# Transformer block: recurrent and windowed attention, then product-key expert feed-forward layer

A Trainium2 kernel in Tile, and a series of changes to it. Each change is traced through the code, then its result is given.

After the mixer, the kernel selects experts per token and evaluates the feed-forward layer densely for tokens 128 to 511 and by row gathers for the first 128. A token loop of 96 trips builds one-hot tiles on the Vector engine, multiplies them on PE into per-expert gates, copies these through `gst` and stores them to the DRAM tensors `gd` in 12 chunks of 32 tokens, the last chunk partly after the loop. The generator `up_steps` advances between trips and computes activations for 64 expert blocks, 22 kept in `ring` and 42 spilled to `kept`. The last loop loads value rows and gates, forms weighted activations and accumulates 128 blocks in six PSUM banks. Code order holds per listed engine inside each `manual_schedule`, and slot releases order the reuse of memory between pools.

## The inputs

The reference program's inputs, by name, type and shape:

~~~text
x: float32 [1, 512, 1024]
ln1_g: float32 [1, 1024]
w_in: float32 [1, 1024, 2464]
b_attn: float32 [1, 768]
mu_shift: float32 [1, 1696]
w0: float32 [1, 512]
w_up: float32 [1, 32, 512]
a0: float32 [1, 512]
a_up: float32 [1, 32, 512]
g_up: float32 [1, 96, 512]
k_k: float32 [1, 512]
k_a: float32 [1, 512]
r_k: float32 [1, 8, 64]
lnx_w: float32 [1, 512]
lnx_b: float32 [1, 512]
attn_sinks: float32 [1, 8]
attn_norm_g: float32 [1, 512]
w_out: float32 [1, 1024, 1024]
ln2_g: float32 [1, 1024]
peer_wq: float32 [1, 1024, 2048]
peer_subkeys: float32 [1, 8, 2, 128, 128]
peer_u: float32 [1, 16384, 1024]
peer_v: float32 [1, 16384, 1024]
lnf_g: float32 [1024]
~~~

## The kernel

This version passes the check below. Parts that the changes do not touch are left out, as marked.

~~~python
import math
from contextlib import ExitStack
import concourse.bass as bass
import concourse.tile as tile
from concourse import mybir
F32 = mybir.dt.float32
F32R = mybir.dt.float32r
BF = mybir.dt.bfloat16
I32 = mybir.dt.int32
U32 = mybir.dt.uint32
AF = mybir.ActivationFunctionType
OP = mybir.AluOpType
AX = mybir.AxisListType
PSUM = bass.MemoryType.PSUM
S = 512
D = 1024
KD = D // 128
NT = S // 128
NB = 128
TOPK = 16
RMS_EPS = 1e-6
LNX_EPS = 64e-5
NEG = -1e30
LOWEST = -3.0e38
DECAY = -math.exp(-0.5)
C_LN1 = 0
C_MU = 8
C_BATT = 22
C_A0 = 28
C_KK = 32
C_KA = 36
C_RK = 40
C_LNW = 44
C_LNB = 48
C_ANG = 52
C_LN2 = 56
NVEC = 64
WS = [31, 34, 22, 48]
AHEAD = 2
LASTG = 120
ND = 384
CH0 = 512 - ND
NCAND = [min(16, 16 // (a + 1)) for a in range(16)]
OFFS = [sum(NCAND[:a]) for a in range(16)]
NC_ = sum(NCAND)
UPS1 = [0, 1, 0, 0] + [2] * 12
UPST = [3] * 8
BEHIND = 10
RING = 22
NSPILL = 42
SPILL = [RING + (i * (128 - RING)) // NSPILL for i in range(NSPILL)]
AHEAD_UP = list(range(RING)) + SPILL
EARLY = 44
def peer_block_kernel(tc, A, out, dbg=None, stop=None):
    with ExitStack() as ctx:
        _emit(ctx, tc, A, out, dbg or {}, stop)
def _emit(ctx, tc, A, out, dbg, stop):
    nc = tc.nc
    V, SC, PE, GP, SY = nc.vector, nc.scalar, nc.tensor, nc.gpsimd, nc.sync
    mm = PE.matmul
    consts = ctx.enter_context(tc.tile_pool(name="consts", bufs=1))
    keep = ctx.enter_context(tc.tile_pool(name="keep", bufs=1))
    def right(name, bufs=1):
        st = ExitStack()
        return st, st.enter_context(tc.tile_pool(name=name, bufs=bufs, side="right", reuse_waits="tile"))
    xst, xp = right("xp")
    xT = xp.tile([128, KD, S], F32, name="xT")
    for k in range(KD):
        SY.dma_start(xT[:, k, :], A["xT"][:, k, :])
    vec = consts.tile([128, NVEC], F32, name="vec")
    SY.dma_start(vec, A["vec"])
    sink = consts.tile([128, 8], F32, name="sink")
    SY.dma_start(sink, A["sink"])
    def vcol(c):
        return vec[:, c:c + 1]
    ones = consts.tile([128, 128], F32, name="ones")
    GP.memset(ones, 1.0)
    ident = consts.tile([128, 128], F32, name="ident")
    GP.affine_select(out=ident, in_=ones[:, :128], pattern=[[1, 128]], compare_op=OP.is_equal,
                     fill=0.0, base=0, channel_multiplier=-1)
    incl = consts.tile([128, 128], F32, name="incl")
    GP.affine_select(out=incl, in_=ones[:, :128], pattern=[[1, 128]], compare_op=OP.is_ge,
                     fill=0.0, base=0, channel_multiplier=-1)
    GP.memset(incl[0:64, 64:128], 0.0)
    gmask = consts.tile([128, 128], F32, name="gmask")
    for p in range(2):
        rows = slice(64 * p, 64 * p + 64)
        GP.affine_select(out=gmask[rows, 0:64], in_=ones[rows, :64], pattern=[[1, 64]],
                         compare_op=OP.is_gt, fill=0.0, base=0, channel_multiplier=-1)
        GP.affine_select(out=gmask[rows, 64:128], in_=ones[rows, :64], pattern=[[1, 64]],
                         compare_op=OP.is_ge, fill=0.0, base=0, channel_multiplier=-1)
    hind = consts.tile([128, 2], F32, name="hind")
    GP.memset(hind, 0.0)
    GP.memset(hind[0:64, 0:1], 1.0)
    GP.memset(hind[64:128, 1:2], 1.0)
    bones = consts.tile([128, 128], F32, name="bones")
    V.tensor_copy(bones[:, 0:64], hind[:, 0:1].to_broadcast([128, 64]))
    V.tensor_copy(bones[:, 64:128], hind[:, 1:2].to_broadcast([128, 64]))
    lmask = consts.tile([128, 5, 32], F32, name="lmask")
    id32 = consts.tile([128, 32], F32, name="id32")
    for q in range(4):
        rows = slice(32 * q, 32 * q + 32)
        GP.affine_select(out=id32[rows], in_=ones[rows, :32], pattern=[[1, 32]],
                         compare_op=OP.is_equal, fill=0.0, base=0, channel_multiplier=-1)
    for lv in range(5):
        b = 1 << lv
# ... lines 107 to 117 left out
    c_ = consts.tile([128, 64], F32, name="c_")
# ... lines 119 to 128 left out
    def split(dst_hi, dst_lo, src, hi_eng=None, lo_eng=None):
        (hi_eng or SC.copy)(dst_hi, src)
        (lo_eng or V).tensor_tensor(out=dst_lo, in0=src, in1=dst_hi.bitcast(F32), op=OP.subtract)
    def mm3(*args, **kw):
        for _ in mm3_(*args, **kw):
            pass
    def mm3_(ps, whi, wlo, ahi, alo, m=128):
        for k in range(KD):
            mm(ps, whi[k][:, :m], ahi[:, k], start=k == 0, stop=False)
            mm(ps, whi[k][:, :m], alo[:, k], start=False, stop=False)
            mm(ps, wlo[k][:, :m], ahi[:, k], start=False, stop=k == KD - 1)
            yield
    def hl(name):
        return (keep.tile([128, KD, S], F32R, name=name + "hi", tag="hi"),
                keep.tile([128, KD, S], F32R, name=name + "lo", tag="lo"))
    front = ExitStack()
    work = front.enter_context(tc.tile_pool(name="work", bufs=2))
    wst = front.enter_context(tc.tile_pool(name="wst", bufs=2))
    ps = front.enter_context(tc.tile_pool(name="ps", bufs=1, space=PSUM))
    def pt(tag, name, shape=(128, 512)):
        return ps.tile(list(shape), F32, name=name, tag=tag, bufs=2)
    def rsqrt(dst, src, w, scale=1.0, add=0.0, floor=None):
        t_ = work.tile([128, 3, w], F32, name="rsq", tag=f"rsq{w}")
# ... lines 152 to 162 left out
    def rms(pool, n, width, name, add_eng):
        acc = pool.tile([128, S], F32, name=name + "acc")
        rs = consts.tile([128, NT], F32, name=name + "rs")
        def take(k, src):
            if k == 0:
                SC.activation(acc, src, AF.Square)
                return
            sq = pool.tile([128, S], F32, name=name + "sq", tag="rsq", bufs=3)
            SC.activation(sq, src, AF.Square)
            (V if k == n - 1 else add_eng).tensor_tensor(out=acc, in0=acc, in1=sq, op=OP.add)
        def scale():
            pss = pt("att", name + "ss", (128, NT))
            for t in range(NT):
                mm(pss[:, t:t + 1], acc[:, t * 128:(t + 1) * 128], ones[:, 0:1], start=True, stop=True)
            rsqrt(rs, pss, NT, 1.0 / width, RMS_EPS)
            return rs
        def spread():
            pb = pt("att", name + "b")
            for t in range(NT):
                mm(pb[:, t * 128:(t + 1) * 128], rs[:, t:t + 1].to_broadcast([128, 128]), ident,
                   start=True, stop=True)
            return pb
# ... lines 185 to 190 left out
    rb = xp.tile([128, S], F32, name="rb")
    SC.copy(rb, pb)
    hhi, hlo = hl("h")
    for k in range(KD):
        h = xp.tile([128, S], F32, name="h", tag="h", bufs=3)
# ... lines 196 to 198 left out
    def weave(a, na, b, nb):
        i = j = 0
        while a or b:
            if a and (not b or i * nb <= j * na):
                i += 1
                if next(a, self_) is self_:
                    a = None
            else:
                j += 1
                if next(b, self_) is self_:
                    b = None
    self_ = object()
    def load_w(src, name="w"):
        his, los = [], []
        for hf in range(2):
            ks = slice(4 * hf, 4 * hf + 4)
            w = wst.tile([128, 4, 128], F32, name=name, tag="w", bufs=3)
            SY.dma_start(w, src[:, ks])
            whi = wst.tile([128, 4, 128], F32R, name=name + "h", tag="wh", bufs=4)
            wlo = wst.tile([128, 4, 128], F32R, name=name + "l", tag="wl", bufs=4)
            split(whi, wlo, w)
            his += [whi[:, k] for k in range(4)]
            los += [wlo[:, k] for k in range(4)]
        return his, los
    def proj(i, m=128):
        whi, wlo = load_w(A["w_in"][i])
        p = pt("proj", "pj")
        yield from mm3_(p[:m], whi, wlo, hhi, hlo, m=m)
        return p[:m]
    def shifted(i, dst, pool, m=128):
        p = yield from proj(i, m)
        pr = pool.tile([128, S + 1], F32, name="pr", tag="pr", bufs=1)
        GP.memset(pr[:m, 0:1], 0.0)
        SC.copy(pr[:m, 1:S + 1], p)
        pm = pool.tile([128, S], F32, name="pm", tag="pm", bufs=1)
        SC.activation(pm[:m], p, AF.Identity, scale=omu[:m, i:i + 1])
        V.scalar_tensor_tensor(dst, pr[:m, 0:S], vec[:m, C_MU + i:C_MU + i + 1], pm[:m],
                               op0=OP.mult, op1=OP.add)
    mix = ExitStack()
    rwk = mix.enter_context(tc.tile_pool(name="rwk", bufs=1))
    pst, prep = right("prep")
    aup = prep.tile([128, S], F32, name="aup", tag="aup")
    SY.dma_start(aup, A["aup"])
    wup = prep.tile([128, S], F32, name="wup", tag="t1")
    SY.dma_start(wup, A["wup"])
    la = prep.tile([128, S], F32, name="la", tag="la")
    ld = [prep.tile([128, S], F32, name=f"ld{t}", tag=f"ld{t}") for t in range(NT)]
    def lora():
        yield from shifted(0, la, prep)
        lw = prep.tile([128, S], F32, name="lw", tag="t2")
        SC.activation(lw, la, AF.Tanh)
        GP.memset(lw[64:96, :], 1.0)
        for t in range(NT):
            p = pt("chain", "pld")
            mm(p, lw[:, t * 128:(t + 1) * 128], wup, start=True, stop=True)
            SC.activation(ld[t], p, AF.Tanh, scale=0.5)
            V.tensor_scalar(ld[t], ld[t], 0.5, 0.5, op0=OP.mult, op1=OP.add)
            yield
    SAV = rwk.tile([128, 4, 8, 2, 64], F32, name="SAV")
    DC = rwk.tile([128, 8, 4], F32, name="DC")
    ARs, BVs, gRs, BKs, TFs = [], [], [], [], []
    def c8(x):
        return x.rearrange("p (c t) -> p c t", t=64)
    ops = {}
    def prepare(j):
        k = prep.tile([128, S], F32, name="k", tag="k", bufs=2)
        yield from shifted(2 + 3 * j + 1, k, prep)
        kk = rwk.tile([128, S], F32, name=f"kk{j}")
        SC.activation(kk, k, AF.Identity, scale=vcol(C_KK + j))
        sq = prep.tile([128, S], F32, name="ksq", tag="t1")
# ... lines 269 to 272 left out
        kn = work.tile([128, NT, 2], F32, name="kn", tag="kn")
# ... lines 274 to 281 left out
        r = prep.tile([128, S], F32, name="r", tag="r", bufs=1)
        yield from shifted(2 + 3 * j, r, prep)
        v = prep.tile([128, S], F32, name="v", tag="v", bufs=2)
# ... lines 285 to 288 left out
        B = prep.tile([128, S], F32, name="B", tag="B", bufs=2)
        SC.activation(B, pa, AF.Tanh, scale=0.5, bias=ha0[:, j:j + 1])
        kf = prep.tile([128, S], F32, name="kf", tag="t2")
# ... lines 292 to 298 left out
        E = prep.tile([128, 8, 65], F32, name="E", tag="E", bufs=1)
        GP.memset(E[:, :, 0:1], 1.0)
        SC.activation(E[:, :, 1:65], c8(pl), AF.Exp, scale=DECAY)
        Ei = prep.tile([128, S], F32, name="Ei", tag="Ei", bufs=1)
        SC.activation(Ei, pl, AF.Exp, scale=-DECAY)
        GP.tensor_copy(DC[:, :, j:j + 1], E[:, :, 64:65])
        AR = rwk.tile([128, 8, 128], F32, name=f"AR{j}")
# ... lines 306 to 317 left out
    def products(j):
        k, v, B, AR = ops.pop(j)
        gA = prep.tile([128, 8, 2, 64], F32, name="gA", tag="gA", bufs=1)
        gR = rwk.tile([128, 8, 2, 64], F32, name=f"gR{j}")
# ... lines 322 to 347 left out
        BK = rwk.tile([128, 8, 2, 64], F32, name=f"BK{j}")
# ... lines 349 to 367 left out
        def t32(dst, src):
            V.transpose(dst.rearrange("p g t -> p (g t)"), src.rearrange("p g t -> p (g t)"))
        LC = prep.tile(G32, F32, name="LC", tag="LC")
# ... lines 371 to 374 left out
        TT = prep.tile(G32, F32, name="TT", tag="TT", bufs=2)
        V.tensor_tensor(out=TT, in0=LC, in1=lmask[:, 0, None, :].to_broadcast(G32), op=OP.mult)
        V.tensor_tensor(out=TT, in0=TT, in1=id32[:, None, :].to_broadcast(G32), op=OP.add)
        for lv in range(1, 5):
            Lb = prep.tile(G32, F32, name="Lb", tag="Lb")
            GP.tensor_tensor(out=Lb, in0=LC, in1=lmask[:, lv, None, :].to_broadcast(G32), op=OP.mult)
            Tn = prep.tile(G32, F32, name="Tn", tag="Tn", bufs=2)
# ... lines 382 to 388 left out
            Q = prep.tile(G32, F32, name="Q", tag="Q", bufs=1)
# ... lines 390 to 397 left out
            T2 = prep.tile(G32, F32, name="TT2", tag="TT", bufs=2)
            V.tensor_tensor(out=T2, in0=TT, in1=pq, op=OP.add)
            yield
            TT = T2
        Tn = prep.tile(G32, F32, name="Tn", tag="Tn", bufs=2)
        t32(Tn, TT)
        TF = rwk.tile([128, 8, 64], F32, name=f"TF{j}")
# ... lines 405 to 415 left out
        Q = prep.tile(G32, F32, name="Q", tag="Q", bufs=1)
# ... lines 417 to 433 left out
    def attention_columns():
        kP = late["kP"] = [prep.tile([128, S], F32, name=f"kP{kv}", tag=("aup", "r")[kv]) for kv in range(2)]
        GP.memset(kP[0][64:128], 0.0)
        GP.memset(kP[1][0:64], 0.0)
        gup = late["gup"] = prep.tile([128, S], F32, name="gup", tag="la")
        sg = late["sg"] = prep.tile([96, S], F32, name="sg", tag="Ei")
        vt = late["vt"] = prep.tile([128, NT, 128], F32, name="vt", tag="t2")
        SY.dma_start(gup, A["gup"])
        for j in range(4):
            p = yield from proj(14 + j)
            q = prep.tile([128, S], F32, name=f"q{j}", tag=f"ld{j}")
# ... lines 445 to 451 left out
        vA = prep.tile([128, S], F32, name="vA", tag="t1")
# ... lines 453 to 470 left out
    def group_norm(t):
# ... lines 472 to 476 left out
        sq = prep.tile([128, 4, 128], F32, name="ysq", tag="E")
# ... lines 478 to 482 left out
        vr = work.tile([128, 4, 2], F32, name="vr", tag="vr")
# ... lines 484 to 500 left out
    chk = mix.enter_context(tc.tile_pool(name="chk", bufs=2))
    def recurrence():
        Z = None
        for t in range(NT):
            yT = chk.tile([128, 4, 128], F32, name="yT", tag="yT", bufs=3)
            for c in (2 * t, 2 * t + 1):
                if c:
# ... lines 508 to 512 left out
                    X = chk.tile([128, 4, 64], F32, name="X", tag="X")
# ... lines 514 to 544 left out
                if c < 7:
                    Zn = chk.tile([128, 4, 64], F32, name="Z", tag="Z")
# ... lines 547 to 552 left out
                    Z = Zn
# ... lines 554 to 558 left out
    band = prep.tile([128, 256], F32, name="band", tag="LC")
# ... lines 560 to 564 left out
    def window(t):
        w0 = 0 if t else 128
        return slice(t * 128, (t + 1) * 128), w0, w0 // 128
    def scores(t, jj):
        tk, w0, b0 = window(t)
        ks = slice((t - 1) * 128 + w0, (t + 1) * 128)
        W = 256 - w0
        hs = sink.rearrange("p (k j) -> p k j", k=2)[:, :, 2 * jj:2 * jj + 2]
        Ps = prep.tile([128, 2, 2, 256], F32, name="Ps", tag=("gA", "Ps0", "Ps1")[(2 * t + jj) % 3])
# ... lines 574 to 581 left out
        st = work.tile([128, 4, 2, 2], F32, name="st", tag="st", bufs=4)
# ... lines 583 to 602 left out
    def outs(t, jj, Ps):
        tk, w0, b0 = window(t)
        if jj == 0:
            oTs[t] = prep.tile([128, 4, 128], F32, name="oT", tag="v", bufs=2)
        oT = oTs[t]
        for e in range(2):
            j = 2 * jj + e
            pT = pt("tinv", "pT", (128, 2, 2, 128))
            for kv in range(2):
                for b in range(b0, 2):
                    PE.transpose(pT[:, kv, b, :], Ps[:, kv, e, b * 128:(b + 1) * 128], ident)
            PT = prep.tile([128, 2, 2, 128], F32, name="PT", tag="k", bufs=2)
            SC.copy(PT[:, :, b0:], pT[:, :, b0:])
            po = pt("tinv", "po", (128, 128))
            for b in range(b0, 2):
                for kv in range(2):
                    mm(po[64 * kv:64 * kv + 64], vt[:, t - 1 + b, 64 * kv:64 * kv + 64], PT[:, kv, b, :],
                       start=b == b0, stop=b == 1)
            SC.copy(oT[:, j, :], po)
            yield
    def out_norm(t):
        tk = window(t)[0]
        oT = oTs.pop(t)
        sq = prep.tile([128, 4, 128], F32, name="osq", tag="B", bufs=2)
        SC.activation(sq, oT, AF.Square)
# ... lines 628 to 630 left out
        vr = work.tile([128, 1], F32, name="vro", tag="vro")
        rsqrt(vr, pvr, 1, 1.0 / 512, RMS_EPS)
        yield
        prs = pt("att", "pro", (128, 128))
        mm(prs, vr.to_broadcast([128, 128]), ident, start=True, stop=True)
        for j in range(4):
            V.scalar_tensor_tensor(oT[:, j, :], oT[:, j, :], vcol(C_ANG + j), prs, op0=OP.mult, op1=OP.mult)
# ... lines 638 to 641 left out
    def attention():
        for n in range(8 + AHEAD):
            if n < 8:
                yield from scores(*parts[n])
            if n >= AHEAD:
                m = n - AHEAD
                t, jj = parts[m]
                yield from outs(t, jj, Pss.pop(parts[m]))
                if m % 2 and m > 2:
                    yield from out_norm(t - 1)
                if m == 7:
                    yield from out_norm(t)
    for _ in recurrence():
        pass
    for _ in attention():
        pass
    pst.close()
    mix.close()
    mpst, mp = right("mp")
    x2 = mp.tile([128, NT, D], F32, name="x2")
    h2g = mp.tile([128, D], F32, name="h2g")
    ln2r = mp.tile([128, D], F32, name="ln2r", tag="lnr")
    SY.dma_start(ln2r, A["ln2r"])
    iota = mp.tile([128, 128], F32, name="iota")
    GP.iota(iota, pattern=[[1, 128]], base=0, channel_multiplier=0, allow_small_or_imprecise_dtypes=True)
    pust, pool_u = right("pu", 2)
    acts = {}
    us = {}
    def up_load(b):
        u = pool_u.tile([128, KD, 128], F32, name="u", tag="u", bufs=4)
        SY.dma_start(u, A["uT"][b])
        us[b] = u
    def up_split(b):
        uh = pool_u.tile([128, KD, 128], F32R, name="uh", tag="uh")
        ul = pool_u.tile([128, KD, 128], F32R, name="ul", tag="ul")
        split(uh, ul, us.pop(b), lo_eng=GP if 0 < b < 20 else V)
        us[b] = uh, ul
    wqs = {}
    def wq_load(hc):
        if hc < 16:
            if hc < 2:
                wqs[hc] = pool_u.tile([128, KD, 128], F32, name="wq", tag="u", bufs=4)
            else:
                wqs[hc] = tk.tile([128, KD, 128], F32, name="wq", tag="wq", bufs=2)
            SY.dma_start(wqs[hc], A["wq"][hc])
    def wq_split(hc):
        if hc < 16:
            pool, c = (pool_u, "u") if hc < 2 else (tk, "wq")
            whi = pool.tile([128, KD, 128], F32R, name="wqh", tag=c + "h", bufs=2)
            wlo = pool.tile([128, KD, 128], F32R, name="wql", tag=c + "l", bufs=2)
            split(whi, wlo, wqs[hc], lo_eng=GP)
            wqs[hc] = whi, wlo
    x2st, x2p = right("x2p")
    xT = x2p.tile([128, KD, S], F32, name="x2T")
    SY.dma_start(xT, A["xT"])
    take, scale, spread = rms(x2p, KD, D, "n2", GP)
    for i in range(KD):
        whi, wlo = load_w(A["w_out"][i])
        p = pt(("proj", "chain")[i % 2], "pj")
        for _ in mm3_(p, whi, wlo, yhi, ylo):
            pass
        V.tensor_tensor(out=xT[:, i, :], in0=xT[:, i, :], in1=p, op=OP.add)
        if i:
# ... lines 705 to 713 left out
    if stop == "x2":
        for j in range(KD):
            SY.dma_start(dbg["y"][:, j, :], yhi[:, j, :].bitcast(F32))
        SY.dma_start(dbg["x2"], xT)
        x2st.close()
        pust.close()
        mpst.close()
        front.close()
        return
    pe_ = ExitStack()
    pe_.enter_context(tc.manual_schedule(engines={mybir.EngineType.PE}))
    rs2 = scale()
    for k in range(KD):
        p = pt("tinv", "px2", (128, NT, 128))
        for t in range(NT):
            PE.transpose(p[:, t, :], xT[:, k, t * 128:(t + 1) * 128], ident)
        SC.copy(x2[:, :, k * 128:(k + 1) * 128], p)
        if k == 2:
            pb = spread()
    pe_.close()
    hhi, hlo = hl("h2")
    for k in range(KD):
        h = x2p.tile([128, S], F32, name="h2", tag="h2", bufs=4)
        V.scalar_tensor_tensor(h, xT[:, k, :], vcol(C_LN2 + k), pb, op0=OP.mult, op1=OP.mult)
        split(hhi[:, k, :], hlo[:, k, :], h, lo_eng=GP if k % 3 else V)
    front.close()
    x2st.close()
    main = ExitStack()
    ring = main.enter_context(tc.tile_pool(name="ring", bufs=1, reuse_waits="tile"))
    psA = main.enter_context(tc.tile_pool(name="psA", bufs=1, space=PSUM, reuse_waits="tile"))
    tkst = ExitStack()
    pss_ = ExitStack()
    psT = pss_.enter_context(tc.tile_pool(name="psT", bufs=1, space=PSUM, reuse_waits="tile"))
    def up_product(b):
        uh, ul = us.pop(b)
        p = psA.tile([128, ND], F32, name="pA", tag="pA", bufs=2)
        for i, _ in enumerate(mm3_(p, [uh[:, k] for k in range(KD)], [ul[:, k] for k in range(KD)],
                                   hhi[:, :, CH0:], hlo[:, :, CH0:])):
            if i % 4 == 3:
                yield
        us[b] = p
    kept = {b: nc.dram_tensor(f"acts{b}", (128, ND), F32, kind="Internal").ap() for b in SPILL}
    def up_act(b, now=True):
        if now:
            a = acts[b] = ring.tile([128, ND], F32, name="act", tag="act", bufs=RING)
        else:
            a = ring.tile([128, ND], F32, name="actd", tag="actd", bufs=2)
        SC.activation(a, us.pop(b), AF.Gelu)
        if not now:
            SC.dma_start(kept[b], a)
    def act_back(b):
        acts[b] = ring.tile([128, ND], F32, name="act", tag="act", bufs=RING)
        SY.dma_start(acts[b], kept[b])
    def up_steps():
        B = AHEAD_UP
        up_load(2)
        up_split(0)
        for n, b in enumerate(B):
            if n + 3 < len(B):
                up_load(B[n + 3])
            if n + 1 < len(B):
                up_split(B[n + 1])
            for i, _ in enumerate(up_product(b)):
                if i == 0 and n:
                    up_act(B[n - 1], n - 1 < RING)
                yield
        up_act(B[-1], False)
    sst, selp = right("selp")
    sg_ = selp.tile([128, 3, NT, 8, TOPK], F32, name="sg_")
    tk = tkst.enter_context(tc.tile_pool(name="tk", bufs=1, side="right", reuse_waits="tile"))
    subk = tk.tile([128, 16, 128], F32, name="subk")
    SY.dma_start(subk, A["subk"])
    offs = tk.tile([128, 2, 15], F32, name="offs")
    for a in range(1, 16):
# ... lines 788 to 790 left out
    def top(rows):
        for v_, _, x in rows:
            V.max(v_[:, 0:8], x)
        for v_, i_, x in rows:
            V.max_index(i_[:, 0:8], v_[:, 0:8], x)
        for v_, _, x in rows:
            V.match_replace(x, v_[:, 0:8], x, LOWEST)
        for v_, _, x in rows:
            V.max(v_[:, 8:16], x)
        for v_, i_, x in rows:
            V.max_index(i_[:, 8:16], v_[:, 8:16], x)
    def choose(h0, tv, ti):
        E_ = GP if h0 < 6 else V
        fi = tk.tile([128, 2, 8, TOPK], F32, name="fi", tag="fi", bufs=2)
        V.tensor_copy(fi, ti)
        df = tk.tile([128, 2, 8, 15], F32, name="df", tag="df", bufs=2)
        E_.tensor_tensor(out=df, in0=fi[:, :, :, 1:16], in1=fi[:, :, :, 0:15], op=OP.subtract)
        E_.tensor_tensor(out=df[:, 0], in0=df[:, 0], in1=offs[:, 1, None, :].to_broadcast([128, 8, 15]), op=OP.add)
        cand = tk.tile([128, 8, NC_], F32, name="cand", tag="cand", bufs=2)
        s1, s2 = tv[:, 0], tv[:, 1]
        for a in range(8):
            n = NCAND[a]
            E_.tensor_tensor(out=cand[:, :, OFFS[a]:OFFS[a] + n], in0=s1[:, :, a:a + 1].to_broadcast([128, 8, n]),
                             in1=s2[:, :, 0:n], op=OP.add)
        E_.tensor_tensor(out=cand[:, :, OFFS[8]:], in0=s1[:, :, 8:16], in1=s2[:, :, 0:1].to_broadcast([128, 8, 8]),
                         op=OP.add)
        yield
        bv_ = tk.tile([128, 8, TOPK], F32, name="bv", tag="bv", bufs=2)
        bp = tk.tile([128, 8, TOPK], U32, name="bp", tag="bp", bufs=2)
# ... lines 820 to 824 left out
        gs = tk.tile([128, 8], F32, name="gs", tag="gs", bufs=2)
        ex = tk.tile([128, 8, TOPK], F32, name="ex", tag="ex", bufs=2)
        V.tensor_tensor(out=ex, in0=bv_, in1=bv_[:, :, 0:1].to_broadcast([128, 8, TOPK]), op=OP.subtract)
        if h0 == 6:
            SC.activation(ex, ex, AF.Exp)
        pf = tk.tile([128, 8, TOPK], F32, name="pf", tag="pf", bufs=2)
        V.tensor_copy(pf, bp)
        ro = tk.tile([128, 8, TOPK], F32, name="ro", tag="ro", bufs=2)
        rn = tk.tile([128, 8, TOPK], U32, name="rn", tag="rn", bufs=2)
        def pick(src, steps, base, dst):
            ges = []
            for hh in range(2):
                hs = slice(4 * hh, 4 * hh + 4)
                ge = tk.tile(B815, F32, name="ge", tag="ge", bufs=2)
# ... lines 839 to 861 left out
        HT = [128, 2, NT, TOPK]
        def by_tile(i):
            return sg_[:, i, :, h0:h0 + 2, :].rearrange("p t h s -> p h t s")
        def by_head(x):
            return x.rearrange("p (h t) s -> p h t s", t=NT)
# ... lines 867 to 871 left out
    ET = mybir.EngineType
    mst = ExitStack()
    mst.enter_context(tc.manual_schedule(engines={ET.Pool, ET.DVE, ET.Activation, ET.PE, ET.SP}))
    def steps(gen, n):
        for _ in range(n):
            next(gen, None)
    ups = up_steps()
    todo = iter(())
    wq_load(2)
    for hc in range(16):
        h_, c_h = hc // 2, hc % 2
        if hc % 4 == 0:
            tv = tk.tile([128, 2, 8, TOPK], F32, name="tv", tag="tv", bufs=2)
            ti = tk.tile([128, 2, 8, TOPK], U32, name="ti", tag="ti", bufs=2)
        if hc:
            wq_split(hc + 1)
        wq_load(hc + 3)
        whi, wlo = wqs.pop(hc)
        p = psT.tile([128, 512], F32, name="pq", tag="pq", bufs=2)
        mm3(p, [whi[:, k] for k in range(KD)], [wlo[:, k] for k in range(KD)], hhi, hlo)
        q = tk.tile([128, 512], F32, name="q", tag="q", bufs=2)
        SC.copy(q, p)
        steps(ups, UPS1[hc])
        steps(todo, 1)
        p = psT.tile([128, NT, 128], F32, name="psc", tag="psc", bufs=2)
        for t in range(NT):
            mm(p[:, t, :], q[:, t * 128:(t + 1) * 128], subk[:, hc, :], start=True, stop=True)
        sc = tk.tile([128, NT, 128], F32, name="sc", tag="sc", bufs=2)
        SC.copy(sc, p)
        gs_ = [4 * (h_ % 2) + t for t in range(NT)]
        top([(tv[:, c_h, g], ti[:, c_h, g], sc[:, g % 4, :]) for g in gs_])
        steps(todo, 1)
        if hc % 4 == 3:
            todo = choose(h_ - 1, tv, ti)
    for i, _ in enumerate(todo):
        steps(ups, UPST[i])
    if "sel" in dbg:
        for t in range(NT):
            SY.dma_start(dbg["sel"][t], sg_[:, :, t])
    ix = mp.tile([128, 2, 128], I32, name="ix")
    gt = mp.tile([128, 128], F32, name="gt")
    s0, s1, s2 = (sg_[:, i, 0].rearrange("p h s -> p (h s)") for i in range(3))
    V.tensor_copy(gt, s0)
    V.scalar_tensor_tensor(ix[:, 0], s1, 128.0, s2, op0=OP.mult, op1=OP.add)
    V.scalar_tensor_tensor(ix[:, 1], s2, 128.0, s1, op0=OP.mult, op1=OP.add)
    tkst.close()
    tkst = ExitStack()
    tk = tkst.enter_context(tc.tile_pool(name="oh", bufs=1, side="right", reuse_waits="tile"))
    gp_ = main.enter_context(tc.tile_pool(name="gp", bufs=1, reuse_waits="tile"))
    ac = gp_.tile([128, 128], F32, name="ac", tag="ac")
    scr = gp_.tile([128, D], F32, name="scr", tag="scr")
    rows = {}
    def gather(j):
        r_ = gp_.tile([128, D], F32, name="row", tag="row", bufs=4)
        w_, jj = j // 128, j % 128
        GP.indirect_dma_start(r_, None, A["vB"].rearrange("b p d -> (b p) d") if w_ else A["u"],
                              bass.IndirectOffsetOnAxis(ap=ix[:, w_, jj:jj + 1], axis=0))
        rows[j] = r_
    def gathered(j):
        if j == 128:
            SC.activation(ac, ac, AF.Gelu)
            V.tensor_tensor(out=ac, in0=ac, in1=gt, op=OP.mult)
        r_ = rows.pop(j)
        w_, jj = j // 128, j % 128
        if w_:
            V.scalar_tensor_tensor(x2[:, 0, :], r_, ac[:, jj:jj + 1], x2[:, 0, :], op0=OP.mult, op1=OP.add)
        else:
            V.scalar_tensor_tensor(scr, r_, 1.0, h2g, op0=OP.mult, op1=OP.mult, accum_out=ac[:, jj:jj + 1])
    TC, GI = 32, 4
    NG = 128 // GI
    NTC = ND // TC
    NG0 = 4
    gd = [[nc.dram_tensor(f"gates{t}_{g0}", (n, 128, GI * TC), F32, kind="Internal").ap() for g0, n in
           (((0, NG0), (NG0, NG - NG0)) if t == NTC - 1 else ((0, NG),))] for t in range(NTC)]
    B4 = [128, 4, 128]
    ib = iota[:, None, :].to_broadcast(B4)
    hot = {}
    def one_hots(n):
        t, t0 = CH0 // 128 + n // 32, n % 32 * 4
        if t >= NT:
            return
        if t0 == 0:
            sT = tk.tile([128, 3, 128], F32, name="sT", tag="sT", bufs=2)
            p = psT.tile([128, 3, 128], F32, name="psT", tag="sel", bufs=2)
            for i in range(3):
                PE.transpose(p[:, i, :], sg_[:, i, t].rearrange("p h s -> p (h s)"), ident)
            SC.copy(sT, p)
            hot["s"] = sT
        sT = hot["s"]
        ts = slice(t0, t0 + 4)
        O1 = tk.tile(B4, F32, name="O1", tag="O1", bufs=4)
        O2 = tk.tile(B4, F32, name="O2", tag="O2", bufs=4)
        V.tensor_tensor(out=O2, in0=ib, in1=sT[:, 2, ts, None].to_broadcast(B4), op=OP.is_equal)
        V.tensor_tensor(out=O2, in0=O2, in1=sT[:, 0, ts, None].to_broadcast(B4), op=OP.mult)
        V.tensor_tensor(out=O1, in0=ib, in1=sT[:, 1, ts, None].to_broadcast(B4), op=OP.is_equal)
        hot[n] = O1, O2
# ... lines 968 to 970 left out
    def pieces(ci):
        return ([(0, NG0)] + [(g, 4) for g in range(NG0, NG, 4)]) if ci == NTC - 1 else [(0, NG)]
    done = asked = 0
    left = 2 * len(AHEAD_UP) - sum(UPS1) - sum(UPST) - BEHIND
    for n in range(8 * NTC):
        one_hots(n + 3)
        O1, O2 = hot.pop(n)
        ci, t4 = n // 8, n % 8
        if t4 == 0:
            gst = tk.tile([128, NG, GI, TC], F32, name="gst", tag="gst", bufs=2)
        p = psT.tile(B4, F32, name="pG", tag=("sel", "pq", "psc")[n % 3], bufs=2)
        for u in range(4):
            mm(p[:, u, :], O1[:, u, :], O2[:, u, :], start=True, stop=True)
        SC.copy(gst[:, :, :, t4 * 4:t4 * 4 + 4].rearrange("p n g t -> p (n g) t"), p.rearrange("p t e -> p e t"))
        if t4 == 7:
            writes = []
            for g0, n_ in pieces(ci):
                d = gd[ci][g0 >= NG0 and ci == NTC - 1]
                d0 = NG0 if d.shape[0] == NG - NG0 else 0
                writes.append((d[g0 - d0:g0 - d0 + n_].rearrange("n p x -> p n x"),
                               gst[:, g0:g0 + n_].rearrange("p n g t -> p n (g t)")))
            SY.dma_start(*writes.pop(0))
        steps(ups, (n + 1) * left // (8 * NTC) - n * left // (8 * NTC))
        while asked < (n + 1) * EARLY // (8 * NTC):
            gather(asked)
            asked += 1
# ... lines 997 to 999 left out
    tkst.close()
    sst.close()
    pss_.close()
    pv_ = main.enter_context(tc.tile_pool(name="pv", bufs=2, side="right", reuse_waits="tile"))
    psO = main.enter_context(tc.tile_pool(name="psO", bufs=1, space=PSUM, reuse_waits="tile"))
    fresh = [b for b in range(RING, 128) if b not in SPILL]
    cost = [4 if RING + b in fresh else 2 for b in range(127)]
    def upto(b):
        return min(256, EARLY + (256 - EARLY) * sum(cost[:b + 1]) // sum(cost[:LASTG + 1]))
    vs, ws, gts = {}, {}, {}
    def gate_load(g):
        gts[g] = pv_.tile([128, NTC, GI, TC], F32, name="gts", tag="gts", bufs=2)
        for i in range(NTC):
            d, n = (gd[i][0], g) if len(gd[i]) == 1 or g < NG0 else (gd[i][1], g - NG0)
            SY.dma_start(gts[g][:, i], d[n].rearrange("p (g t) -> p g t", t=TC))
    def load(b):
        if b >= 128:
            return
        if b % GI == 0:
            gate_load(b // GI)
        vs[b] = pv_.tile([128, D], F32, name="v", tag="v", bufs=4)
        SY.dma_start(vs[b], A["vB"][b])
        if RING + b in fresh:
            up_load(RING + b)
    def weigh(b):
        if b >= 128:
            return
        w_ = pv_.tile([128, ND], F32, name="w_", tag="w_")
        GP.tensor_tensor(out=w_.rearrange("p (n t) -> p n t", t=TC),
                         in0=acts.pop(b).rearrange("p (n t) -> p n t", t=TC),
                         in1=gts[b // GI][:, :, b % GI, :], op=OP.mult)
        ws[b] = w_
    def prepare_block(b):
        if b >= 128:
            return
        wh = pv_.tile([128, ND], F32R, name="wh", tag="wh")
        wl = pv_.tile([128, ND], F32R, name="wl", tag="wl")
        split(wh, wl, ws.pop(b))
        vh = pv_.tile([128, D], F32R, name="vh", tag="vh")
        vl = pv_.tile([128, D], F32R, name="vl", tag="vl")
        split(vh, vl, vs.pop(b))
        ws[b] = wh, wl, vh, vl
        if RING + b in fresh:
            up_split(RING + b)
    acc = [psO.tile([128, 512], F32, name=f"acc{i}") for i in range(2 * ND // 128)]
    while writes:
        steps(ups, 1)
        for w in writes[:2]:
            SY.dma_start(*w)
        writes = writes[2:]
    for b in range(3):
        load(b)
    steps(ups, BEHIND - 6)
# ... lines 1053 to 1055 left out
    for _ in ups:
        pass
    mst.close()
    pst_ = ExitStack()
    pst_.enter_context(tc.manual_schedule(engines={ET.Pool, ET.DVE, ET.Activation, ET.PE, ET.SP}))
    lnf = mp.tile([128, D], F32, name="lnfr", tag="lnr")
    SY.dma_start(lnf, A["lnfr"])
    halves = [slice(h * 512, h * 512 + 512) for h in range(2)]
    def accumulate(b, i):
        wh, wl, vh, vl = ws[b]
        ts = slice(i * 128, (i + 1) * 128)
        for o, ds_ in zip(acc[2 * i:2 * i + 2], halves):
            mm(o, wh[:, ts], vh[:, ds_], start=b == 0, stop=False)
            mm(o, wl[:, ts], vh[:, ds_], start=False, stop=False)
            mm(o, wh[:, ts], vl[:, ds_], start=False, stop=b == 127)
    sums = {}
    def residual(t):
        sq = gp_.tile([128, D], F32, name="fsq", tag="scr")
        ss = mp.tile([128, 3], F32, name="fss", tag="fss", bufs=3)
# ... lines 1075 to 1083 left out
        V.tensor_tensor(out=r_, in0=ss[:, 0:1], in1=ss[:, 1:2], op=OP.add)
        SC.activation(r_, r_, AF.Sqrt, scale=1.0 / D, bias=eps_r)
        V.reciprocal(r_, r_)
        yield
        for ds_ in halves:
            V.scalar_tensor_tensor(x2[:, t, ds_], x2[:, t, ds_], r_, lnf[:, ds_], op0=OP.mult, op1=OP.mult)
            SY.dma_start(out[t * 128:(t + 1) * 128, ds_], x2[:, t, ds_])
        yield
    ends = [residual(t) for t in range(NT)]
    for b in range(127):
        load(b + 3)
        prepare_block(b + 1)
        weigh(b + 2)
        if b < 126:
            for i in range(ND // 128):
                accumulate(b, i)
        else:
            for d, i in ((0, 0), (0, 1), (1, 0), (0, 2), (1, 1), (1, 2)):
                accumulate(b + d, i)
        n = RING + b
        if n in fresh:
            for _ in up_product(n):
                pass
        if n - 1 in fresh:
            up_act(n - 1)
        elif n - 1 in kept:
            act_back(n - 1)
        n0, n1 = len(rows), upto(b)
        for j in range(done, done + n0):
            gathered(j)
# ... lines 1114 to 1116 left out
        if b > LASTG:
            steps(ends[0], 1)
    for i in (1, 1, 1, 2, 1, 2, 2, 3, 2, 3, 3, 3):
        steps(ends[i], 1)
    pst_.close()
    main.close()
    pust.close()
    mpst.close()
def _layout(x, ln1_g, w_in, b_attn, mu_shift, w0, w_up, a0, a_up, g_up, k_k, k_a, r_k,
# ... lines 1126 to 1137 left out
    def t128(a):
        return a.reshape(-1, 128).T
# ... lines 1140 to 1167 left out
def kernel(**inputs):
# ... lines 1169 to 1174 left out
    for name, a in arrays.items():
        feeds[f"in_{name}_dram"] = a
        aps[name] = nc.dram_tensor(f"in_{name}_dram", a.shape, mybir.dt.from_np(a.dtype), kind="ExternalInput").ap()
    out = nc.dram_tensor("out_0_dram", (S, D), F32, kind="ExternalOutput").ap()
# ... lines 1179 to 1183 left out
~~~

## The check

Each version is built for the chip and then run in the instruction-level simulator with its race detector on. The run must end, and the outputs must be finite and agree with the reference within bounds. A version can fail by a data race (a PSUM bank conflict among them), a semaphore race, a deadlock, NaN or inf, wrong values, a read of memory that it has not written, or a refusal by the build. The simulator fills memory that was never written with NaN and refuses most reads of bytes that still belong to an earlier tile. Tile gives a tile its slot at its first write; tiles of one tag take their slots in the order in which the code first writes them, while other ready work may be reordered; a deadlock over slots is found when the kernel is built.

## Change 1, to the kernel above

~~~diff
--- before.py
+++ after.py
@@ -45,7 +45,7 @@
 NC_ = sum(NCAND)
 UPS1 = [0, 1, 0, 0] + [2] * 12
 UPST = [3] * 8
-BEHIND = 10
+BEHIND = 8
 RING = 22
 NSPILL = 42
 SPILL = [RING + (i * (128 - RING)) // NSPILL for i in range(NSPILL)]
@@ -760,7 +760,7 @@
             a = ring.tile([128, ND], F32, name="actd", tag="actd", bufs=2)
         SC.activation(a, us.pop(b), AF.Gelu)
         if not now:
-            SC.dma_start(kept[b], a)
+            SY.dma_start(kept[b], a)
     def act_back(b):
         acts[b] = ring.tile([128, ND], F32, name="act", tag="act", bufs=RING)
         SY.dma_start(acts[b], kept[b])
@@ -968,8 +968,6 @@
     V.scalar_tensor_tensor(h2g, x2[:, 0, :], rs2[:, 0:1], ln2r, op0=OP.mult, op1=OP.mult)
     for n in range(3):
         one_hots(n)
-    def pieces(ci):
-        return ([(0, NG0)] + [(g, 4) for g in range(NG0, NG, 4)]) if ci == NTC - 1 else [(0, NG)]
     done = asked = 0
     left = 2 * len(AHEAD_UP) - sum(UPS1) - sum(UPST) - BEHIND
     for n in range(8 * NTC):
@@ -983,13 +981,11 @@
             mm(p[:, u, :], O1[:, u, :], O2[:, u, :], start=True, stop=True)
         SC.copy(gst[:, :, :, t4 * 4:t4 * 4 + 4].rearrange("p n g t -> p (n g) t"), p.rearrange("p t e -> p e t"))
         if t4 == 7:
-            writes = []
-            for g0, n_ in pieces(ci):
-                d = gd[ci][g0 >= NG0 and ci == NTC - 1]
-                d0 = NG0 if d.shape[0] == NG - NG0 else 0
-                writes.append((d[g0 - d0:g0 - d0 + n_].rearrange("n p x -> p n x"),
-                               gst[:, g0:g0 + n_].rearrange("p n g t -> p n (g t)")))
-            SY.dma_start(*writes.pop(0))
+            g0 = 0
+            for d in gd[ci]:
+                n_ = d.shape[0]
+                SY.dma_start(d.rearrange("n p x -> p n x"), gst[:, g0:g0 + n_].rearrange("p n g t -> p n (g t)"))
+                g0 += n_
         steps(ups, (n + 1) * left // (8 * NTC) - n * left // (8 * NTC))
         while asked < (n + 1) * EARLY // (8 * NTC):
             gather(asked)
@@ -997,6 +993,9 @@
             if asked > 3:
                 gathered(done)
                 done += 1
+    for _ in ups:
+        pass
+    mst.close()
     tkst.close()
     sst.close()
     pss_.close()
@@ -1042,22 +1041,13 @@
         if RING + b in fresh:
             up_split(RING + b)
     acc = [psO.tile([128, 512], F32, name=f"acc{i}") for i in range(2 * ND // 128)]
-    while writes:
-        steps(ups, 1)
-        for w in writes[:2]:
-            SY.dma_start(*w)
-        writes = writes[2:]
+    pst_ = ExitStack()
+    pst_.enter_context(tc.manual_schedule(engines={ET.Pool, ET.DVE, ET.Activation, ET.PE, ET.SP}))
     for b in range(3):
         load(b)
-    steps(ups, BEHIND - 6)
     weigh(0)
     weigh(1)
     prepare_block(0)
-    for _ in ups:
-        pass
-    mst.close()
-    pst_ = ExitStack()
-    pst_.enter_context(tc.manual_schedule(engines={ET.Pool, ET.DVE, ET.Activation, ET.PE, ET.SP}))
     lnf = mp.tile([128, D], F32, name="lnfr", tag="lnr")
     SY.dma_start(lnf, A["lnfr"])
     halves = [slice(h * 512, h * 512 + 512) for h in range(2)]
~~~

The change writes all gates inside the token loop, sends spills on the `SY` queue, sets `BEHIND` to 8, and drains `ups` and closes `mst` before the pools close. Two things are to be checked: whether no `kept[b]` store on `SY` waits for work queued behind it, and whether `pv_` and `acc` tiles take over memory only after its `tk` and `psT` users finish.

`SY.dma_start(kept[b], a)` waits for the Gelu, which reads a product of PE. That product's `uh` and `ul` come from `up_split`, and its `u` from an `up_load` already ahead on `SY`. `actd` has two slots, so the Gelu also waits for the store of two spills before, again ahead on `SY`. The gate copies in front of it on Activation need a `gst` slot, freed by the gate write issued at `t4 == 7` two chunks earlier. Every wait of the store points to earlier work.

`for d in gd[ci]` stores 32 groups per chunk, and 4 then 28 for the last, at `g0` 0 and 4. `for _ in ups` then runs the steps that remain. The readers of `gst`, `O1`, `O2` and the `psT` tiles all stand before `tkst.close()` and `pss_.close()`. For their bytes, loads into `pv_` therefore wait only on releases whose readers are issued, and the gate writes that `gate_load` reads back are ahead on `SY`. `psT` held three tags of two banks; the six `acc` tiles need six, and `accumulate(0, i)` first writes them after the releases that follow the last `pG` copy.

Verdict: it passes the check.

Result: the version passed the check.

## Change 2, to the kernel above

~~~diff
--- before.py
+++ after.py
@@ -969,7 +969,7 @@
     for n in range(3):
         one_hots(n)
     def pieces(ci):
-        return ([(0, NG0)] + [(g, 4) for g in range(NG0, NG, 4)]) if ci == NTC - 1 else [(0, NG)]
+        return ([(0, NG0)] + [(g, 2) for g in range(NG0, NG, 2)]) if ci == NTC - 1 else [(0, NG)]
     done = asked = 0
     left = 2 * len(AHEAD_UP) - sum(UPS1) - sum(UPST) - BEHIND
     for n in range(8 * NTC):
~~~

The change halves the later pieces of the last gate chunk from four groups to two, so the `while writes` loop runs more often and takes more `ups` steps. Two things are to be checked: whether the pieces cover every group of `gd[NTC - 1]` at the right offset, and whether `up_steps` may finish before `weigh(0)` with its tiles and slots still in a valid order.

`pieces(11)` gives `(0, 4)` and then `(g, 2)` for g = 4, 6, ..., 30, which is 15 pieces covering groups 0 to 31 once each. For g of 4 and above `d` is `gd[11][1]`, whose 28 groups make `d0` equal 4, so piece g goes to `d[g - 4:g - 2]` from `gst[:, g:g + 2]`. The token loop issues `(0, 4)`. The other 14 leave in seven trips of `while writes`, all placed on `SY` ahead of `load(0)`, so the loads that reuse `gst` wait on DMAs in front of them.

`left` is 128 - 25 - 24 - 10 = 69, which plans ten steps for later. The seven trips take seven, and `steps(ups, BEHIND - 6)` asks for four. `next(gen, None)` would accept an ended generator, and `for _ in ups` then runs whatever is left. The final Gelu needs a product already issued and an `actd` slot whose store is earlier on Activation. `weigh(0)` reads `acts[0]` in the separate tag `act`, so taking the steps earlier disturbs no slot.

Verdict: it passes the check.

Result: the version passed the check.

## Change 3, to the kernel above

~~~diff
--- before.py
+++ after.py
@@ -1042,13 +1042,11 @@
         if RING + b in fresh:
             up_split(RING + b)
     acc = [psO.tile([128, 512], F32, name=f"acc{i}") for i in range(2 * ND // 128)]
-    while writes:
-        steps(ups, 1)
-        for w in writes[:2]:
-            SY.dma_start(*w)
-        writes = writes[2:]
-    for b in range(3):
-        load(b)
+    load(0)
+    steps(ups, 2)
+    load(1)
+    steps(ups, 2)
+    load(2)
     steps(ups, BEHIND - 6)
     weigh(0)
     weigh(1)
~~~

The change replaces the `while writes` loop and the loop over `load(b)` with three `load` calls that have `ups` steps between them. Two things are to be checked: whether the `u` slots still serve `up_steps` and `load(1)` in the new order, and whether every part of `gd[NTC - 1]` that `gate_load` reads has been written.

Tag `u` has four slots. The two steps after `load(0)` issue `up_load(B[61])`, `load(1)` issues `up_load(23)`, because 23 is in `fresh`, and the next two issue `up_load(B[62])`. These take the slots of `B[57]`, `B[58]` and `B[59]`. Their readers, the calls of `up_split`, were issued in the rounds of 56, 57 and 58, each before the slot is asked for. The new order serves every load.

In the last chunk `pieces(11)` makes eight pieces of four groups. `SY.dma_start(*writes.pop(0))` stores `(0, 4)` into `gd[11][0]`; seven pairs stay in `writes`. The deleted loop was what issued them, and a pair in a list moves no bytes. `gd[11][1]`, named `gates11_4`, is left unwritten.

`gate_load(0)` to `gate_load(3)` read `gd[11][0]`. In trip b = 13 `load(16)` calls `gate_load(4)`, whose `d[n]` is `gd[11][1][0]`: 128 by 128 elements never stored, so the read delivers NaN. A chip would take whatever HBM held as gates.

Verdict: it produces NaN or inf.

Result: the version produced NaN or inf.

~~~text
NonfiniteError: gates11_4 has 16384 nan elements, 100%
~~~
